# A change to a kernel

A Trainium2 kernel in Tile. Each change is traced through the code before it is run; then its result is given, and at the end why.

## The inputs

From the reference program:

~~~python
D_MODEL = 1024
BATCH = 1
SEQ = 512
DEPTH = 1
GRID_W = 64
CTX_LEN = 256
N_MIX_GROUPS = 4
D_GROUP = D_MODEL // N_MIX_GROUPS
D_MIX = N_MIX_GROUPS * D_GROUP
A_HEADS = 4
A_QK = 32
A_V = D_GROUP // A_HEADS
Q_BLOCK = 128
ROPE_BASE = 10000.0
B_HEADS = 4
B_DIM = D_GROUP // B_HEADS
WIN_R = 8
WIN_C = 16
POOL_SIZES = (2, 4, 8, 16)
POOL_CH = D_GROUP // len(POOL_SIZES)
HY_CH = D_GROUP
HY_ORDER = 2
HY_SHORT = 3
HY_BANDS = 16
HY_EMB = 1 + 2 * HY_BANDS
HY_HIDDEN = 64
HY_SIN_FREQ = 1.0
HY_MIN_DECAY = math.log(1e-2) / 1.5
HY_MAX_DECAY = math.log(1e-2) / 0.3
D_IN = 2 * A_HEADS * 2 * A_QK + A_HEADS * A_V + 3 * B_HEADS * B_DIM + D_GROUP + (HY_ORDER + 1) * HY_CH
N_EXPERTS = 16
N_EXPERT_GROUPS = 4
TOPK_GROUPS = 1
TOP_K = 2
D_EXPERT = 512
EPS = 1e-6
kernel_name = 'hybrid_diffusion_parallel_heads_moe'
F32 = jnp.float32
_drawn_inputs = setup_inputs
def setup_inputs(seed: int = 0) -> dict:
    key = jax.random.key(seed)
    ks = iter(jax.random.split(key, 40))
    def nrm(shape, s):
        return s * jax.random.normal(next(ks), shape, F32)
    return {
        'x': nrm((BATCH, SEQ, D_MODEL), 1.0),
        'c': nrm((BATCH, D_MODEL), 1.0),
        'ctx': nrm((BATCH, CTX_LEN, D_MODEL), 1.0),
        'c_ctx': nrm((D_MODEL,), 1.0),
        'norm1_g': 1.0 + nrm((DEPTH, D_MODEL), 0.1),
        'norm2_g': 1.0 + nrm((DEPTH, D_MODEL), 0.1),
        'ada_w': nrm((DEPTH, D_MODEL, 6 * D_MODEL), 0.5 * D_MODEL ** -0.5),
        'ada_b': nrm((DEPTH, 6 * D_MODEL), 0.02),
        'w_in': nrm((DEPTH, D_MODEL, D_IN), D_MODEL ** -0.5),
        'w_out': nrm((DEPTH, D_MIX, D_MODEL), D_MIX ** -0.5),
        'a_lambda': nrm((DEPTH, 4, A_QK), 0.1),
        'a_subln_g': 1.0 + nrm((DEPTH, A_V), 0.1),
        'b_rpb': nrm((DEPTH, B_HEADS, 2 * WIN_R - 1, 2 * WIN_C - 1), 0.1),
        'pool_w': nrm((DEPTH, len(POOL_SIZES), POOL_CH, POOL_CH), POOL_CH ** -0.5),
        'pool_scale': 1.0 + nrm((DEPTH, D_GROUP), 0.1),
        'hy_short_w': nrm((DEPTH, HY_SHORT, (HY_ORDER + 1) * HY_CH), 0.5),
        'hy_short_b': nrm((DEPTH, (HY_ORDER + 1) * HY_CH), 0.02),
        'hy_f_w1': nrm((DEPTH, HY_EMB, HY_HIDDEN), HY_EMB ** -0.5),
        'hy_f_b1': nrm((DEPTH, HY_HIDDEN), 0.1),
        'hy_f_w2': nrm((DEPTH, HY_HIDDEN, HY_HIDDEN), HY_HIDDEN ** -0.5),
        'hy_f_b2': nrm((DEPTH, HY_HIDDEN), 0.1),
        'hy_f_w3': nrm((DEPTH, HY_HIDDEN, HY_ORDER * 2 * HY_CH), HY_HIDDEN ** -0.5),
        'hy_f_b3': nrm((DEPTH, HY_ORDER * 2 * HY_CH), 0.1),
        'hy_skip': nrm((DEPTH, HY_ORDER, HY_CH), 0.5),
        'router_w': nrm((D_MODEL, N_EXPERTS), D_MODEL ** -0.5),
        'router_b': nrm((N_EXPERTS,), 0.01),
        'moe_w1': nrm((DEPTH, N_EXPERTS, D_MODEL, D_EXPERT), D_MODEL ** -0.5),
        'moe_w3': nrm((DEPTH, N_EXPERTS, D_MODEL, D_EXPERT), D_MODEL ** -0.5),
        'moe_w2': nrm((DEPTH, N_EXPERTS, D_EXPERT, D_MODEL), D_EXPERT ** -0.5),
        'final_g': 1.0 + nrm((D_MODEL,), 0.1),
    }
def setup_inputs(seed=0):
    import zlib
    import numpy as np
    out = dict(_drawn_inputs(seed))
    spreads = {}
    factors = {'a_lambda': 8.0, 'b_rpb': 32.416, 'a_subln_g': 3.203, 'pool_scale': 3.227}
    for name, (base, spread) in spreads.items():
        noise = np.random.default_rng([zlib.crc32(name.encode()), seed]).standard_normal(out[name].shape)
        drawn = base * np.exp(spread * noise) if base else spread * noise
        out[name] = jnp.asarray(drawn.astype(out[name].dtype))
    for name, factor in factors.items():
        out[name] = (out[name] * factor).astype(out[name].dtype)
    return out
~~~

## The kernel

This version passes the check below. Parts that the changes do not touch are left out, as marked.

~~~python
import math
from contextlib import ExitStack
import concourse.bass as bass
import concourse.tile as tile
from concourse import mybir
from concourse._compat import with_exitstack
F32 = mybir.dt.float32
F32R = mybir.dt.float32r
I32 = mybir.dt.int32
AF = mybir.ActivationFunctionType
ALU = mybir.AluOpType
AX = mybir.AxisListType
PSUM = bass.MemoryType.PSUM
DRAM = bass.MemoryType.DRAM
S = 512
# ... lines 16 to 30 left out
C_ID, C_ROT, C_BONE, C_ONES, C_LT = 0, 128, 256, 384, 512
# ... lines 32 to 41 left out
def tile_hybrid_block(ctx, tc, ins, out):
    nc = tc.nc
    V, A, G, T, SY = nc.vector, nc.scalar, nc.gpsimd, nc.tensor, nc.sync
# ... lines 45 to 50 left out
    def classes(pool, *sizes):
        def get(shape, dt, name, bufs=None):
            n = 4 * math.prod(shape[1:])
            for size, cnt in sizes:
                if n <= size:
                    return pool.tile(shape, dt, tag=f"c{size}", name=name, bufs=cnt)
            raise ValueError(name)
        return get
# ... lines 59 to 64 left out
        T.matmul(ps, a[0], b[0], start=start, stop=False)
        T.matmul(ps, a[0], b[1], start=False, stop=False)
        T.matmul(ps, a[1], b[0], start=False, stop=stop)
# ... lines 68 to 73 left out
    dr = ctx.enter_context(tc.tile_pool(name="dr", bufs=1, space=DRAM))
    NRAW, NWH = 2, 2
    class Weights:
        def __init__(self, srcs, ahead=2, tags=("raw",)):
            self.srcs, self.ahead, self.tags = srcs, ahead, tags
            self.raw, self.hi, self.ld, self.n = {}, {}, {}, 0
        def load(self, upto):
            for i in range(len(self.raw), min(upto, len(self.srcs))):
# ... lines 82 to 84 left out
                self.ld[i] = SY.dma_start(t, self.srcs[i][0])
                self.raw[i] = t
        def split(self, upto):
            for i in range(len(self.hi), min(upto, len(self.srcs))):
                self.load(i + 1)
                if not self.srcs[i][1]:
# ... lines 91 to 94 left out
                if len(self.srcs[i]) > 2:
                    self.srcs[i][2](self.raw[i])
                split(hi, lo, self.raw[i], self.srcs[i][1])
                self.hi[i] = [hi, lo]
        def next(self):
            self.n += 1
            return self.get(self.n - 1)
        def get(self, i):
            self.load(i + 1 + self.ahead)
            self.split(i + 1)
            if self.hi[i] is None:
                return self.raw[i]
            return self.hi[i]
    def behind(ins, first, sync=True):
        kind = mybir.DependencyClass.Sync if sync else mybir.DependencyClass.NoSync
        tc.add_manual_dep(ins.ins, first.ins.name, mybir.DependencyInfo(kind, mybir.DependencyReason.DATA),
# ... lines 111 to 127 left out
    SY.dma_start(cvec, ins["cc"])
    ca = cst.tile([128, NC_A], F32, name="ca")
    SY.dma_start(ca, ins["ca"])
    ident = ca[:, C_ID:C_ID + 128]
    rotp = ca[:, C_ROT:C_ROT + 128]
    bone = ca[:, C_BONE:C_BONE + 128]
    ones = ca[:, C_ONES:C_ONES + 128]
# ... lines 135 to 139 left out
    vec = cst.tile([128, ins["vec"].shape[1]], F32, name="vec")
    SY.dma_start(vec, ins["vec"])
# ... lines 142 to 147 left out
    G.dma_start(w1s, ins["hw1"])
    w2s = cst.tile([64, 66], F32, name="w2s")
    G.dma_start(w2s, ins["hw2"])
    epsb = cst.tile([128, 1], F32, name="epsb")
    V.memset(epsb, EPS)
    xd, cd = ins["x"], ins["ctx"]
# ... lines 154 to 161 left out
    rowd = dr.tile([4, 1024], F32, name="rowd")
# ... lines 163 to 166 left out
    def xbank(name, shape=(128, 512)):
        return psx.tile(list(shape), F32, tag="x", name=name, bufs=2)
    def jbank(name, shape=(128, 512)):
        return psx.tile(list(shape), F32, tag="j", name=name, bufs=2)
    def tbank(name, shape=(128, 512)):
        return pst.tile(list(shape), F32, tag="t", name=name, bufs=4)
    W1 = Weights([(ins["ada1"][c], None) for c in range(8)], ahead=5, tags=("raw", "wh", "wl"))
    htp, htp_s = open_pool("htp", "right")
    def hslot(i, shape, name):
        return htp.tile(shape, F32R, tag=f"h{i}", name=name, bufs=1)
# ... lines 177 to 179 left out
        A.activation(dst, ssq, AF.Sqrt, scale=1.0 / n, bias=epsb)
        V.reciprocal(dst, dst)
    def load_x(src, nt, first=None):
        xs = []
        for j in range(nt):
            t = t1.tile([128, 1024], F32, tag="xin", name="xin", bufs=6)
            d = SY.dma_start(t, src[j * 128:(j + 1) * 128, :])
            if first is not None:
                behind(d, first, False)
            xs.append(t)
# ... lines 190 to 203 left out
    SY.dma_start(zt, ins["zt"])
    w3s = fw([65, 1024], F32, "w3s")
    SY.dma_start(w3s, ins["hw3"])
    dec = fw([128, 4, 256], F32, "dec")
    SY.dma_start(dec, ins["dec"])
# ... lines 209 to 212 left out
    SY.dma_start(skp, ins["skip"].partition_broadcast(128))
    dftf = [[dftp.tile([128, 2, 4, 128], F32R, name=f"fwd{ft}{q}") for q in range(2)] for ft in range(2)]
    def sine(dst, p, bias):
        u = fw([64, 512], F32, "su")
        k = fw([64, 512], F32, "sk")
        V.tensor_scalar(u, p, bias, None, op0=ALU.add)
        V.tensor_scalar(k, u, TWO_PI_INV, MAGIC, op0=ALU.mult, op1=ALU.add)
        V.tensor_scalar(k, k, MAGIC, None, op0=ALU.subtract)
        V.scalar_tensor_tensor(u, k, -PI_A, u, op0=ALU.mult, op1=ALU.add)
        V.scalar_tensor_tensor(u, k, -PI_B, u, op0=ALU.mult, op1=ALU.add)
        V.scalar_tensor_tensor(u, k, -PI_C, u, op0=ALU.mult, op1=ALU.add)
        V.tensor_scalar(u, u, PI_MAX, -PI_MAX, op0=ALU.min, op1=ALU.max)
        A.activation(dst, u, AF.Sin)
    def filters():
        p = xbank("f1", (64, 512))
        T.matmul(p, w1s, zt, start=True, stop=True)
# ... lines 229 to 232 left out
        p = xbank("f2", (64, 512))
# ... lines 234 to 238 left out
        for n in range(2):
            hh = fw([128, 4, 2, 256], F32, "hh")
            sqs = fw([128, 2, 256], F32, "sqs")
            for j in range(4):
                p = xbank("f3")
                T.matmul(p, h2[:, j * 128:(j + 1) * 128], w3s[:, n * 512:(n + 1) * 512], start=True, stop=True)
                V.tensor_tensor(hh[:, j], p.rearrange("p (a c) -> p a c", a=2),
                                dec[:, j, None, :].to_broadcast([128, 2, 256]), op=ALU.mult)
# ... lines 247 to 250 left out
                if n == 0 and j in (1, 2):
                    for q in range(2):
                        behind(G.dma_start(dftf[j - 1][q], ins["dftf"][:, j - 1, q]), W1.ld[LD_D])
# ... lines 254 to 261 left out
            ss = xbank("ss", (128, 256))
            for dd in range(2):
                T.matmul(ss, ones, sqs[:, dd, :], start=(dd == 0), stop=(dd == 1))
# ... lines 265 to 268 left out
            for ft in range(2):
                fwd = dftf[ft]
                pk = []
                for m in range(4):
                    p = xbank("fk", (128, 256))
                    for st in range(2):
                        j = (m % 2) * 2 + st
                        mm3(p, [w[:, st, m, :] for w in fwd], [w[:, j] for w in hsp["s" if m < 2 else "d"]],
                            st == 0, st == 1)
                    if m % 2 == 0:
                        t2 = fw([128, 2, 256], F32, "fk")
                        pk.append(t2)
                    V.tensor_tensor(t2[:, m % 2], p, rn, op=ALU.mult)
                    if m == 0:
                        V.scalar_tensor_tensor(t2[:, 0], skp[:, n], 1.0 / 512.0, t2[:, 0], op0=ALU.mult, op1=ALU.add)
                    yield m % 2
                k = fw([128, 4, 256], F32, "kt")
                G.tensor_add(k[:, 0, :], pk[0][:, 0], pk[0][:, 1])
                G.tensor_add(k[:, 1, :], pk[1][:, 0], pk[1][:, 1])
                G.tensor_sub(k[:, 2, :], pk[0][:, 0], pk[0][:, 1])
                G.tensor_sub(k[:, 3, :], pk[1][:, 1], pk[1][:, 0])
# ... lines 290 to 295 stand in the diff
    sel = cst.tile([34, 2], F32, name="sel")
    V.memset(sel, 0.0)
    for q in (0, 32):
        V.tensor_copy(sel[q:q + 2], ident[q:q + 2, q:q + 2])
    adr = [t1.tile([34, 256], F32, name=f"adr{i}") for i in range(2)]
    for t in adr:
        V.memset(t, 0.0)
    def ada1():
        for c in range(8):
            wv = W1.next().rearrange("p (k n) -> p k n", k=8)
            p = jbank("ad", (34, 256))
            for k in range(8):
                q = k % 2 * 32
                T.matmul(p[q:q + 2], sl[:, k, :], wv[:, k, :], start=(k < 2), stop=(k >= 6))
# ... lines 310 to 315 left out
        V.tensor_tensor(md, pm, adab[:, :, None].to_broadcast([128, 16, 2]), op=ALU.add)
        V.tensor_scalar_add(m1, md[:, 8:16, :], 1.0)
        V.tensor_tensor(m1, m1, n1g[:, :, None].to_broadcast([128, 8, 2]), op=ALU.mult)
    def modulate(xs, vi):
        nt = len(xs)
        n = nt * 128
        for k in range(8):
            p = tbank("xt")
            for j in range(nt):
                T.transpose(p[:, j * 128:(j + 1) * 128], xs[j][:, k * 128:(k + 1) * 128], ident)
# ... lines 326 to 331 left out
            V.tensor_scalar(hf[:, :n], p[:, :n], m1[:, k, vi:vi + 1], md[:, k, vi:vi + 1], op0=ALU.mult, op1=ALU.add)
# ... lines 333 to 336 left out
        for _ in range(n):
            next(g, None)
    some(flt, 3)
    norm_x(xs_l)
    ad1 = ada1()
    some(ad1, 4)
    some(flt, 5)
    run(ad1)
    hT = [[hslot(q * 2 + i, [128, 4, 512], f"ht{q}{i}") for i in range(2)] for q in range(2)]
    hC = [hslot(4 + q, [128, 8, 256], f"hc{q}") for q in range(2)]
    xs_c = load_x(cd, 2, W1.ld[7])
    run(modulate(xs_l, 0))
    norm_x(xs_c)
# ... lines 350 to 393 stand in the diff
            t = t.rearrange("p (k n) -> p k n", k=4)
            g = gb["g1"][:, None, half * 512:(half + 1) * 512].to_broadcast([128, 4, 512])
# ... lines 396 to 402 stand in the diff
    def flush():
        while fins:
            ada_fin(*fins.pop())
    def mid(g, get):
        k = GS.index(g) + 1
# ... lines 408 to 419 stand in the diff
        return [t.rearrange("p (k n) -> p k n", k=8) for t in w]
    def proj_T(g, with_ctx, use, get=None):
        w = proj_w(g)
        for m in range(2):
            pl = jbank("pl")
            for k in range(8):
                mm3(pl, [t[:, k, m * 128:(m + 1) * 128] for t in w], [hT[q][k // 4][:, k % 4, :] for q in range(2)],
                    k == 0, k == 7)
                if k % 2 == 1:
                    yield
            pc = None
            if with_ctx:
                pc = jbank("pc", (128, 256))
# ... lines 433 to 437 left out
            if m == 0:
                mid(g, get)
            use(m, pl, pc)
    def proj_N(g, use, get):
        w = proj_w(g)
        for j in range(6):
            p = jbank("pn", (128, 256))
# ... lines 445 to 450 left out
            if j == 2:
                mid(g, get)
            use(j, p)
    mixt, put = {}, []
    def put_mix(get, kt_, src):
# ... lines 456 to 459 left out
        put.append(kt_)
        t = get([128, 2, 512], F32R, "mx")
        split(t[:, 0], t[:, 1], src)
        SY.dma_start(mixd[kt_ // 2, :, :, kt_ % 2, :], f(t[:]))
# ... lines 464 to 474 left out
    def use_aqk(dst, rope, scale=1.0):
        def use(m, pl, pc):
# ... lines 477 to 480 left out
            t = pw([128, 512], F32, "at")
# ... lines 482 to 490 left out
            for i in range(2):
                SY.dma_start(dst[i, m * 128:(m + 1) * 128, :], f(qs[:, i, :n]))
        return use
    def put_v(dst, get):
        def use(j, p):
            t = get([128, 256], F32, "bvs")
            (A.copy if j % 2 else V.tensor_copy)(t, p)
            SY.dma_start(dst[j * 128:(j + 1) * 128, :], t)
        return use
    def projA():
        rope = pw([128, 2, 512], F32, "rope")
        G.dma_start(rope, ins["rope"])
# ... lines 503 to 515 left out
    def short_conv(u, g, m, pl):
# ... lines 517 to 519 left out
        A.activation(u, hb, AF.Identity, scale=shw[:, 6 + ct:7 + ct], bias=shb[:, ct:ct + 1])
        V.scalar_tensor_tensor(u[:, 1:512], hb[:, 0:511], shw[:, ct:ct + 1], u[:, 1:512], op0=ALU.mult, op1=ALU.add)
        V.scalar_tensor_tensor(u[:, 0:511], hb[:, 1:512], shw[:, 12 + ct:13 + ct], u[:, 0:511], op0=ALU.mult,
                               op1=ALU.add)
    def tr_time(u):
        p = sbank("ut")
        uu = u.rearrange("p (s q) -> p s q", q=2)
        for j in range(4):
            T.transpose(p[:, j * 128:(j + 1) * 128], uu[:, (j % 2) * 128:(j % 2) * 128 + 128, j // 2], ident)
# ... lines 529 to 542 left out
    for par in range(2):
        for q in range(2):
            G.dma_start(dfti[par][q], ins["dfti"][:, par, q])
    def spectra(n, src, ys, n0, n1):
        for ft in range(2):
            fwd = dftf[ft]
            K = hw([128, 4, 256], F32, "kt")
            SY.dma_start(K, kspec[n, ft])
            bank = xbank if ft == 0 else sbank
            pe, po = bank("pe"), bank("po")
            for par, pp in ((0, pe), (1, po)):
                for cs in range(2):
                    for st in range(2):
                        mm3(pp[:, cs * 256:(cs + 1) * 256],
                            [w[:, st, cs * 2 + par, :] for w in fwd],
# ... lines 558 to 585 left out
            ys.append(y)
            if ft == 1:
                yield n1 - n1 // 2
    def hyconv():
# ... lines 590 to 592 left out
        for par in range(2):
            p = xbank("pz")
            gi = dfti[par]
            for st in range(2):
                for ft in range(2):
                    for cs in range(2):
                        mm3(p[:, st * 256:(st + 1) * 256],
                            [gi[q][:, ft, cs, st * 128:(st + 1) * 128] for q in range(2)],
                            [ys[ft][:, q, par * 2 + cs, :] for q in range(2)],
                            ft == 0 and cs == 0, ft == 1 and cs == 1)
# ... lines 603 to 608 left out
        for m in range(2):
            p = xbank("py")
            for par in range(2):
                for ft in range(2):
                    for cs in range(2):
                        mm3(p[:, par * 256:(par + 1) * 256],
                            [ys[ft][:, q, par * 2 + cs, m * 128:(m + 1) * 128] for q in range(2)],
                            [dfti[par][q][:, ft, cs, :] for q in range(2)],
                            ft == 0 and cs == 0, ft == 1 and cs == 1)
            o = hw([128, 512], F32, "mo")
            for par in range(2):
                V.tensor_tensor(o.rearrange("p (c q r) -> p q r c", q=2, r=8)[:, par],
                                p[:, par * 256:(par + 1) * 256].rearrange("p (r c) -> p r c", r=8),
                                x2c[:, m, :].rearrange("p (r c q) -> p q r c", r=8, q=2)[:, par], op=ALU.mult)
# ... lines 623 to 637 left out
    SY.dma_start(gb["g1"], rowd[0].partition_broadcast(128))
# ... lines 639 to 643 left out
    def attnA():
        avs = aw([128, 6, 256], F32, "av")
        SY.dma_start(avs, avd.rearrange("(j p) c -> p j c", p=128))
        tiles = [(h, qt) for h in range(4) for qt in range(4)]
        qk, ss, st = {}, {}, {}
        def load(h):
            qs = aw([96, 2, 512], F32R, "qst")
            ks = aw([96, 2, 768], F32R, "kst")
            for cmp in range(2):
                r0 = h * 64 + cmp * 32
                for i, (qi, ki) in enumerate(((0, 0), (1, 0), (0, 1))):
                    SY.dma_start(f(qs[i * 32:(i + 1) * 32, cmp, :]), qd[qi, r0:r0 + 32, :])
                    SY.dma_start(f(ks[i * 32:(i + 1) * 32, cmp, :]), kd[ki, r0:r0 + 32, :])
# ... lines 657 to 664 left out
        def av(h, qp, aT):
            po = xbank("poA", (128, 256))
# ... lines 667 to 670 left out
        def soft(ti, h, qt):
# ... lines 672 to 675 left out
            for cmp in range(2):
                s = ss.pop((h, qt, cmp))
# ... lines 678 to 680 left out
                if ti + 1 < 16:
                    scores(*tiles[ti + 1], cmp)
# ... lines 683 to 688 left out
            V.scalar_tensor_tensor(a, e[:, 1, :], l[:, 1:2], a, op0=ALU.mult, op1=ALU.add)
            prob[h, qt] = a
            yield 1
        def outp(h, qt):
            a = prob.pop((h, qt))
# ... lines 694 to 699 left out
            for g in range(2):
                n = 4 if g == 0 else 2
                p = xbank("tA", (128, n * 128))
                for i in range(n):
                    c = g * 4 + i
                    T.transpose(p[:, i * 128:(i + 1) * 128], a[:, c * 128:(c + 1) * 128], ident)
# ... lines 706 to 712 left out
            if qt == 3 and h % 2 == 1:
# ... lines 714 to 717 left out
                p = xbank("msA")
# ... lines 719 to 722 left out
                V.tensor_scalar(o2, o2, sub_g, 0.8, op0=ALU.mult, op1=ALU.mult)
# ... lines 724 to 729 left out
        for ti, (h, qt) in enumerate(tiles):
            yield from soft(ti, h, qt)
            if ti >= LAG:
                yield from outp(*tiles[ti - LAG])
        for ti in range(16 - LAG, 16):
            yield from outp(*tiles[ti])
# ... lines 736 to 749 left out
        A.activation(q, pl, AF.Copy, scale=-0.125)
# ... lines 751 to 754 left out
    G.dma_start(icn, ins["icnt"])
    pwt = cst.tile([128, 2, 128], F32, name="pwt")
    G.dma_start(pwt, ins["poolw"])
    late = []
    def use_pool(m, pl, pc):
# ... lines 760 to 770 left out
            G.tensor_add(s4[64:128, 2:527], s2[64:128, 1:526], s2[64:128, 3:528])
            G.tensor_mul(sm[64:128], s4[64:128, PAD:PAD + 512], icn[64:128, 0, :])
        else:
            G.tensor_add(s4[:, 2:527], s2[:, 1:526], s2[:, 3:528])
            G.tensor_add(s2[:, 4:525], s4[:, 2:523], s4[:, 6:527])
            G.tensor_mul(sm[0:64], s2[0:64, PAD:PAD + 512], icn[0:64, 1, :])
            G.tensor_add(s4[64:128, 8:520], s2[64:128, 4:516], s2[64:128, 12:524])
            G.tensor_mul(sm[64:128], s4[64:128, PAD:PAD + 512], icn[64:128, 1, :])
        G.tensor_sub(sm, sm, ub[:, PAD:PAD + 512])
        def fin():
            p = jbank("pp")
            T.matmul(p, pwt[:, m, :], sm, start=True, stop=True)
            o = pw([128, 512], F32, "po")
            A.activation(o.rearrange("p (c r) -> p r c", r=8), p.rearrange("p (r c) -> p r c", r=8), AF.Copy,
# ... lines 785 to 794 stand in the diff
        for i, _ in enumerate(proj_N(5, put_v(bvd, pw), pw)):
            if i in (2, 3):
                late.pop(0)()
            yield
# ... lines 799 to 805 stand in the diff
        pw_s.close()
        htp_s.close()
        rel["rt"], _s = open_pool("rt", "right")
        ctx.enter_context(_s)
        rel["r2"], rel["r2_s"] = open_pool("r2", "right")
        for g in range(2):
            mixt[g] = rel["r2"].tile([128, 2, 2, 512], F32R, tag="r2", name=f"mix{g}", bufs=2)
        for kt_ in put:
            if kt_ < 4:
                G.dma_start(f(mixt[kt_ // 2][:, :, kt_ % 2]), mixd[kt_ // 2, :, :, kt_ % 2])
        bp_, rel["bp"] = open_pool("bp", "right")
        def bw(shape, dt, name, n):
            return bp_.tile(shape, dt, tag=name, name=name, bufs=n)
        far = [bw([128, 2, 512], F32R, "bq", 1), bw([128, 2, 768], F32R, "bk", 1)]
        bvs = [(bw([128, 6, 128], F32, "bv", 2), bw([128, 3, 128], F32, "bvx", 2)) for _ in range(2)]
        b1 = [bw([128, 4, 256], F32, "bias", 2) for _ in range(2)]
        e1 = bw([128, 4, 256], F32, "eT", NET)
        o1 = bw([128, 512], F32, "oB", 2)
        tiles = [(h, qt) for h in range(4) for qt in range(4)]
        ld, sB, st = {}, {}, {}
        def load(hp):
            if hp == 0:
                bk, bq = near["bk"], near["bq"]
            else:
                bq, bk = far
                SY.dma_start(f(bk[:]), bkd)
                SY.dma_start(f(bq[:]), bqd)
            bv, bvx = bvs[hp]
            cs_ = slice(hp * 128, hp * 128 + 128)
            SY.dma_start(bv, bvd[:, cs_].rearrange("(j p) c -> p j c", p=128))
            SY.dma_start(bvx, bvd[64:448, cs_].rearrange("(j p) c -> p j c", p=128))
            ld[hp] = (bq, bk, bv, bvx)
        def load_bias(h):
            bias = b1[h] if h < 2 else bw([128, 4, 256], F32, "bias", 2)
            SY.dma_start(bias, ins["bias"][h])
            ld["b", h] = bias
        def scores(h, qt):
            bq, bk, _, _ = ld[h // 2]
            rr = slice((h % 2) * 64, (h % 2) * 64 + 64)
            p = jbank("sB")
# ... lines 846 to 854 left out
        for ti, (h, qt) in enumerate(tiles):
            if qt == LQ and h + 1 < 4:
                load_bias(h + 1)
            if ti == LT:
                load(1)
            if qt == 0 and h % 2 == 0:
                st["os"] = o1 if h == 0 else bw([128, 512], F32, "oB", 2)
            _, _, bv, bvx = ld[h // 2]
            bias = ld["b", h]
            p = sB.pop((h, qt))
            e = bw([128, 512], F32, "eB", NEB)
            ml = cst.tile([128, 4], F32, tag="ml", name="ml", bufs=6)
            V.tensor_sub(e[:, :256], p[:, :256], bias[:, qt, :])
            A.copy(e[:, 256:], p[:, 256:])
            V.tensor_reduce(ml[:, 0:1], e, axis=AX.X, op=ALU.min)
            A.activation(e, e, AF.Exp, scale=-1.0, bias=ml[:, 0:1], accum_out=ml[:, 1:2])
            V.reciprocal(ml[:, 1:2], ml[:, 1:2])
            A.activation(e, e, AF.Copy, scale=ml[:, 1:2])
            yield 1
# ... lines 874 to 886 stand in the diff
            eT = st["eT"]
            p = xbank("tB")
            for i in range(4):
                T.transpose(p[:, i * 128:(i + 1) * 128], e[:, i * 128:(i + 1) * 128], ident)
            (A.copy if ti % 2 else V.tensor_copy)(eT[:, :, qq * 128:qq * 128 + 128],
                                                  p.rearrange("p (c q) -> p c q", q=128))
            if qq == 1:
                yield 1
                qp = qt // 2
                po = xbank("poB", (128, 256))
                for i in range(2):
                    T.matmul(po, bv[:, 4 + i, :], eT[:, 2 + i, :], start=(i == 0), stop=False)
                for q2 in range(2):
# ... lines 900 to 909 left out
    def load_mix(pool, g):
        mixt[g] = pool.tile([128, 2, 2, 512], F32R, name=f"mix{g}")
        SY.dma_start(f(mixt[g][:]), mixd[g])
# ... lines 913 to 917 left out
    for n in attnA():
        acc_ += n * RATE
        while acc_ >= 1:
# ... lines 921 to 931 left out
    def wo_unit(w, half, j, kh, ks):
        p = psb.tile([128, 512], F32, tag="w", name="pw", bufs=4)
        for k in ks:
            mt = mixt[kh * 2 + k // 2]
            mm3(p, [mt[:, q, k % 2, j * 128:(j + 1) * 128] for q in range(2)],
                [w[q].rearrange("p (k n) -> p k n", k=4)[:, k, :] for q in range(2)], k == ks[0], k == ks[-1])
        xv = xl[j][:, half * 512:(half + 1) * 512]
        V.tensor_add(xv, p, xv)
    w2 = []
    def wout1():
        for g in (3, 2):
            load_mix(wd_, g)
        for j in range(4):
            SY.dma_start(xl[j], xd[j * 128:(j + 1) * 128, :])
        SY.dma_start(rw, ins["rw"])
        SY.dma_start(n2b, ins["n2g"].partition_broadcast(128))
# ... lines 948 to 950 left out
        for half in range(2):
            w = W2.next()
            for j in range(4):
                wo_unit(w, half, j, 1, (2, 3, 0, 1))
                yield
        for half in range(2):
            w2.append(W2.next())
            for j in range(4):
                wo_unit(w2[half], half, j, 0, (0, 1, 2))
# ... lines 960 to 973 left out
    def brow(i, name):
        t = we([128, 1024], F32, name)
        SY.dma_start(t, rowd[i].partition_broadcast(128))
# ... lines 977 to 979 left out
    V.scalar_tensor_tensor(mcol[:, 1], mcol[:, 1], 1.0, n2c, op0=ALU.add, op1=ALU.mult)
    rwb = we([128, 8, 16], F32, "rwb")
    V.tensor_tensor(rwb, rw, mcol[:, 0, :, None].to_broadcast([128, 8, 16]), op=ALU.mult)
# ... lines 983 to 985 left out
    p = jbank("b16", (128, 16))
    T.matmul(p, ones, rsum, start=True, stop=True)
    A.copy(b16, p)
    rw2 = rt_.tile([128, 8, 16], F32, name="rw2")
    V.tensor_tensor(rw2, rw, mcol[:, 1, :, None].to_broadcast([128, 8, 16]), op=ALU.mult)
    sh2b, sc2b = brow(1, "sh2b"), brow(2, "sc2b")
    V.scalar_tensor_tensor(sc2b, sc2b, 1.0, n2b, op0=ALU.add, op1=ALU.mult)
    plT = {}
    def rlogit(j, half):
        p = psb.tile([128, 512], F32, tag="w", name="tH", bufs=4)
        for i in range(4):
            k = half * 4 + i
            T.transpose(p[:, i * 128:(i + 1) * 128], xl[j][:, k * 128:(k + 1) * 128], ident)
        ht = we([128, 4, 128], F32, "htr")
        A.copy(ht, p.rearrange("p (c q) -> p c q", q=128))
        if half == 0:
            plT[j] = jbank("plT", (16, 128))
        for i in range(4):
            k = half * 4 + i
            T.matmul(plT[j], rw2[:, k, :], ht[:, i, :], start=(k == 0), stop=(k == 7))
    put_h = {}
    def rnorm(j):
# ... lines 1008 to 1010 left out
        A.activation(s1, xv, AF.Square, accum_out=r)
# ... lines 1012 to 1014 left out
        p = xbank("pl2", (128, 16))
        T.transpose(p, lt, ident[0:16, 0:16])
        V.scalar_tensor_tensor(lg[:, j, :], p, r, b16, op0=ALU.mult, op1=ALU.add)
        G.dma_start(xld[j * 128:(j + 1) * 128, :], xv)
        hl = we([128, 1024], F32, "hl")
        for n in range(2):
            cs_ = slice(n * 512, n * 512 + 512)
            V.scalar_tensor_tensor(hl[:, cs_], xv[:, cs_], r, sc2b[:, cs_], op0=ALU.mult, op1=ALU.mult)
# ... lines 1023 to 1026 left out
    units = [(j, half) for j in range(4) for half in range(2)]
    for n, (j, half) in enumerate(units):
        wo_unit(w2[half], half, j, 0, (3,))
        if n > 0:
            rlogit(*units[n - 1])
            if half == 0:
# ... lines 1033 to 1049 left out
    b4 = lambda t: t[:, None, :].to_broadcast([128, 4, 16])
    mx = small([128, 4, 1], "r_mx")
    V.tensor_reduce(mx, lg, axis=AX.X, op=ALU.max)
    sco = small([128, 4, 16], "r_sc")
    V.tensor_tensor(sco, lg, mx.to_broadcast([128, 4, 16]), op=ALU.subtract)
# ... lines 1055 to 1058 left out
    V.tensor_reduce(mx, sco, axis=AX.X, op=ALU.add)
    V.reciprocal(mx, mx)
    V.tensor_tensor(sco, sco, mx.to_broadcast([128, 4, 16]), op=ALU.mult)
    sel = small([128, 4, 16], "r_sel")
    V.tensor_tensor(sel, sco, b4(rbias), op=ALU.add)
# ... lines 1064 to 1069 left out
    V.tensor_reduce(fl(gs), pr, axis=AX.X, op=ALU.max)
    def ranks(dst, src, n, nm):
        t = small([128, n, 4, 2, 4], "rk" + nm)
        o = src[:, :, None, :].to_broadcast([128, n, 4, 4])
        m = src[:, :, :, None].to_broadcast([128, n, 4, 4])
        V.tensor_tensor(t[:, :, :, 0, :], o, m, op=ALU.is_equal)
        V.tensor_tensor(t[:, :, :, 1, :], o, m, op=ALU.is_gt)
        V.tensor_tensor(t[:, :, :, 0, :], t[:, :, :, 0, :], bef[:, None].to_broadcast([128, n, 4, 4]), op=ALU.mult)
# ... lines 1078 to 1085 left out
    for k in range(2):
        V.scalar_tensor_tensor(jg(oh[:, k]), jg(erk), float(k), gm.to_broadcast([128, 16, 4]), op0=ALU.is_equal,
                               op1=ALU.mult)
    M = small([128, 4, 16], "r_M")
    V.tensor_add(M, oh[:, 0], oh[:, 1])
    pc_ = xbank("pcnt", (128, 64))
    T.matmul(pc_, ones, fl(M), start=True, stop=True)
    pp_ = xbank("ppos", (128, 64))
    T.matmul(pp_, ltri, fl(M), start=True, stop=True)
# ... lines 1095 to 1098 left out
    V.scalar_tensor_tensor(key, cnt, 16.0, ekey, op0=ALU.mult, op1=ALU.add)
    cmp_ = small([128, 16, 16], "r_cmp")
    V.tensor_tensor(cmp_, key[:, None, :].to_broadcast([128, 16, 16]),
                    key[:, :, None].to_broadcast([128, 16, 16]), op=ALU.is_gt)
    rk = small([128, 16], "r_rk")
    V.tensor_reduce(rk, cmp_, axis=AX.X, op=ALU.add)
# ... lines 1105 to 1108 left out
    V.tensor_scalar(un, rk, ND_LO - 0.5, -3.0, op0=ALU.is_gt, op1=ALU.mult)
# ... lines 1110 to 1121 left out
    def place(get, base, op):
        s_ = get([128, 4, 16], F32, "p_s")
        v_ = get([128, 4, 16], F32, "p_v")
        V.scalar_tensor_tensor(s_, pos, 1.0 / 128.0, b4(base), op0=ALU.mult, op1=ALU.add)
        V.scalar_tensor_tensor(v_, pos, -1.0 / 64.0, b4(un), op0=ALU.mult, op1=op)
        V.tensor_mul(s_, s_, v_)
        t_ = get([128, 2, 4, 16], F32, "p_t")
        V.tensor_tensor(t_, oh, s_[:, None].to_broadcast([128, 2, 4, 16]), op=ALU.mult)
        sk = get([128, 8], F32, "p_sk")
        V.tensor_reduce(sk.rearrange("p (k j) -> p k j", k=2), t_, axis=AX.X, op=ALU.add)
        q_ = get([128, 8], F32, "p_q")
        V.tensor_scalar(q_, sk, MAGIC, None, op0=ALU.add)
        V.tensor_scalar(q_, q_, MAGIC, None, op0=ALU.subtract)
        r_ = get([128, 8], F32, "p_r")
        V.tensor_sub(r_, sk, q_)
        V.tensor_scalar(r_, r_, 128.0, 128.0 * HALF, op0=ALU.mult, op1=ALU.add)
        return q_, r_
    def spread(ohp, q_, r_, msk, k4, nt):
        o = V.tensor_tensor(ohp[:, k4], iota[:, None, :].to_broadcast([128, 4, 128]),
                        r_[:, k4, None].to_broadcast([128, 4, 128]), op=ALU.is_equal)
        V.tensor_tensor(msk[:, k4], iota[:, None, 0:nt].to_broadcast([128, 4, nt]),
                        q_[:, k4, None].to_broadcast([128, 4, nt]), op=ALU.is_equal)
        return o
    def lookup(p, ohp, oht, msk, val, k4, after=None, vafter=None):
        nt, nv = msk.shape[2], val.shape[2]
        o = V.tensor_tensor(oht[:, k4], msk[:, k4, None, :].to_broadcast([128, 4, nv, nt]),
                        val[:, k4, :, None].to_broadcast([128, 4, nv, nt]), op=ALU.mult)
# ... lines 1149 to 1161 left out
    pid = xbank("pid", (128, 1, NS))
# ... lines 1163 to 1167 left out
    V.tensor_scalar(ids, pid, OOB, None, op0=ALU.add)
    NXG = 2
    order = [0, 1, 2, 8, 3, 9, 10, 4, 11, 5, 12, 6, 13, 7, 14, 15]
    tiles = []
    for s in order:
        for q in range(2 if ND_LO <= s < ND_LO + ND else 1):
            col = s + q + (s > ND_LO) + (s > ND_LO + 1)
            tiles.append((s, q, s < ND_LO or s >= NE - NSM or (s == ND_LO + 1 and q == 1), col))
# ... lines 1176 to 1181 left out
        return G.indirect_dma_start(out=xg[0:rows], out_offset=None, in_=hld[:, :],
                                    in_offset=bass.IndirectOffsetOnAxis(ap=tab["ids"][0:rows, 0, tix:tix + 1], axis=0),
                                    bounds_check=511, oob_is_err=False)
# ... lines 1185 to 1188 left out
    behind(V.tensor_tensor(tt, oh, sco[:, None].to_broadcast([128, 2, 4, 16]), op=ALU.mult), crit, False)
    V.tensor_reduce(gate, tt, axis=AX.X, op=ALU.add)
# ... lines 1191 to 1193 left out
    V.tensor_tensor(gate, gate, gsum[:, None, :].to_broadcast([128, 2, 4]), op=ALU.mult)
# ... lines 1195 to 1200 left out
    pgt = jbank("pgt", (128, 2, NS))
# ... lines 1202 to 1207 left out
    behind(V.tensor_tensor(cmp_, rk[:, None, :].to_broadcast([128, 16, 16]),
                           iota[:, 0:16, None].to_broadcast([128, 16, 16]), op=ALU.is_equal), crit, False)
    V.tensor_tensor(cmp_, cmp_, iota[:, None, 0:16].to_broadcast([128, 16, 16]), op=ALU.mult)
    eos = small([128, 16], "r_eos")
    V.tensor_reduce(eos, cmp_, axis=AX.X, op=ALU.add)
# ... lines 1213 to 1215 left out
    behind(V.tensor_scalar(cap, un, -64.0, None, op0=ALU.mult), crit, False)
    cd = small([128, 16], "r_cd")
    V.tensor_sub(cd, cnt, cap)
    nx = small([128, 16], "r_nx")
    V.tensor_scalar(nx, cd, 0.5, None, op0=ALU.is_gt)
    for th in (128.5, 256.5, 384.5):
        V.scalar_tensor_tensor(nx, cd, th, nx, op0=ALU.is_gt, op1=ALU.add)
# ... lines 1223 to 1225 left out
    V.tensor_tensor_scan(xi, nx, zz, 0.0, op0=ALU.add, op1=ALU.add)
# ... lines 1227 to 1240 left out
    mw = ins["moe_w"]
    mwr = mw.rearrange("e c p n -> (e c p) n")
    g2b = rb_.tile([128, 1024], F32, tag="gb", name="g2b", bufs=1)
    SY.dma_start(g2b, rowd[3].partition_broadcast(128))
    def x_prep(xg, get, small=False):
        r = 64 if small else 128
        xT = get([128, 8, r], F32, "xT")
        for g in range(2):
            p = psm.tile([128, 4, r], F32, tag="tp", name="tpx", bufs=2)
            for i in range(4):
                k = g * 4 + i
                T.transpose(p[:, i, :], xg[0:r, k * 128:(k + 1) * 128], ident[0:r, 0:r])
# ... lines 1253 to 1257 left out
    def R(key, ins):
        rec.setdefault(key, ins)
        return ins
# ... lines 1261 to 1270 left out
    def up(st, c, w):
        if c == 0:
            tag, n = st.get("pt", ("h", 2))
# ... lines 1274 to 1278 left out
    def act(st, tix, get):
        ph = st["ph"]
        r = 128
        if st["small"]:
            r = 64
            sb = get([64, 2, 512], F32, "hsum")
# ... lines 1285 to 1288 left out
        hs = get([r, 512], F32, "hs")
        z = "z" if st is sts[-1] else "-"
        R("si" + z, A.activation(hs, ph[:, 0], AF.Silu))
        R("st" + z, V.scalar_tensor_tensor(hs, hs, tab["gsl"][0:r, tix:tix + 1], ph[:, 1], op0=ALU.mult, op1=ALU.mult))
        st["hs"] = hs
    def act_t(st, get):
        r = 64 if st["small"] else 128
        p = psm.tile([128, 4, r], F32, tag="tp", name="tph", bufs=2)
        for i in range(4):
            R("xt%d" % i + ("z" if st is sts[-1] else "-"),
              T.transpose(p[:, i, :], st["hs"][:, i * 128:(i + 1) * 128], ident[0:r, 0:r]))
        z = "z" if st is sts[-1] else "-"
        st["hx"] = get([128, 4, r], F32, "hx")
# ... lines 1302 to 1313 left out
                st["py"] = [p[:, 0], psm.tile([128, 512], F32, tag="tp", name="y1", bufs=2)]
# ... lines 1315 to 1330 left out
    def finish(st, tix, get, parts=1):
        r = 64 if st["small"] else 128
        ysb = get([r, 1024], F32, "ysb")
# ... lines 1334 to 1343 left out
        G.indirect_dma_start(out=xld[:, :],
                             out_offset=bass.IndirectOffsetOnAxis(ap=tab["ids"][0:r, 0, tix:tix + 1], axis=0),
                             in_=ysb, in_offset=None, bounds_check=511, oob_is_err=False, compute_op=ALU.add)
    AHEAD = 3
    LAST = 2
    of = lambda s: [t for t, x in enumerate(tiles) if x[0] == s]
# ... lines 1350 to 1361 left out
    for i, (t, c) in enumerate(steps):
        k = (tiles[t][0], c)
        if k not in chunks:
            chunks.append(k)
# ... lines 1366 to 1368 left out
    def paced(ins):
        if len(flight) >= 3:
            tc.add_manual_dep(ins.ins, flight[-3].ins.name,
                              mybir.DependencyInfo(mybir.DependencyClass.Sync, mybir.DependencyReason.DATA),
                              reason="loads in flight")
        flight.append(ins)
# ... lines 1375 to 1386 left out
    def load_w(t, s, c):
        if s < 2:
            src = mw[s, c]
        else:
            if s not in eids:
                eids[s] = SY.value_load(eosi[0:1, s:s + 1], min_val=0, max_val=NE - 1)
            src = mw[bass.ds(eids[s], 1), c].rearrange("e p n -> p (e n)")
        if (s, c) not in byc:
            paced(SY.dma_start(t, src))
            return
        src = mw[bass.ds(eids[s], 1), 4:6].rearrange("e c p (k n) -> p (e c) k n", k=2)
        for cs_ in cuts((s, c)):
            o = (c - 4) * 512
            for i in range(2):
                ld = SY.dma_start(k4v(t)[:, 2 * i:2 * i + 2, cs_], src[:, i, :, o + cs_.start:o + cs_.stop])
            flight.append(ld)
# ... lines 1403 to 1412 left out
    def ensure(k, i):
        while k not in raws or (len(raws) < len(chunks) and
# ... lines 1415 to 1429 left out
    V.tensor_copy(dup, ident[:, None, 0:64].to_broadcast([128, 2, 64]))
# ... lines 1431 to 1443 left out
    def dense_oh():
        t = mo_.tile([128, NDN, 512], F32R, tag="xg", name="ohd", bufs=NXG)
        for i in range(NDN):
            ohd.append(t[:, i])
# ... lines 1448 to 1450 left out
    def dense_y(st, get, n, cs):
        if n == 0:
            st["yd"] = [get([64, 1024], F32, "ysb"), get([128, 1024], F32R, "yhi")]
        for c in cs:
# ... lines 1455 to 1476 left out
    for i, (t, c) in enumerate(steps):
# ... lines 1478 to 1480 left out
        while prepped[0] < len(tiles) and first[prepped[0]] <= i + AHEAD:
# ... lines 1482 to 1503 left out
    half = lambda t, i: t[:, (i % 2) * 1024:(i % 2) * 1024 + 1024]
    big, n = [], len(chunks)
    while len(big) < 5:
        if ring[n % NS_][0] not in (rc_, wsp):
            big.append(ring_tile(n, "fin"))
        n += 1
    xvs = [half(big[j // 2], j) for j in range(4)]
    os_ = [half(big[2 + j // 2], j) for j in range(4)]
    fg = half(big[4], 0)
    r0 = [cst.tile([128, 2], F32, name=f"xr{j}") for j in range(4)]
    SY.dma_start(fg, ins["fg"].partition_broadcast(128))
    def last(skip=0):
        for j in range(4):
            o = SY.dma_start(xvs[j], xld[j * 128:(j + 1) * 128, :])
            if j == 0:
                behind(o, flight[-1], False)
        for n in range(2):
# ... lines 1521 to 1523 left out
            for j in range(4):
# ... lines 1525 to 1534 left out
                R(f"t{j}", V.scalar_tensor_tensor(o[:, H[1]], xv[:, H[1]], r, fg[:, H[1]], op0=ALU.mult, op1=ALU.mult))
                for h in H:
                    SY.dma_start(out[j * 128:(j + 1) * 128, h], o[:, h])
# ... lines 1538 to 1548 left out
    with tc.If(nxv > 0):
# ... lines 1550 to 1559 left out
        for i in range(6):
            V.tensor_scalar(wi[:, :, i], xe, 768.0, 128.0 * i, op0=ALU.mult, op1=ALU.add)
        V.tensor_tensor(wi, wi, tokid[:, 0:1, None].to_broadcast([128, NX, 6]), op=ALU.add)
# ... lines 1563 to 1565 left out
        V.tensor_sub(xb, xi, nx)
        V.scalar_tensor_tensor(xb, cap, -1.0 / 128.0, xb, op0=ALU.mult, op1=ALU.add)
# ... lines 1568 to 1572 left out
        for nm, val in (("i", vid), ("g", vg)):
# ... lines 1574 to 1579 left out
            px.append(p)
# ... lines 1581 to 1609 left out
def _consts():
# ... lines 1611 to 1637 left out
    row = (t_of // 64).astype(f32)
    col = (t_of % 64).astype(f32)
    ang = np.concatenate([row[:, None] * inv, col[:, None] * inv], axis=-1).astype(f32)
    cs = np.stack([np.cos(ang), np.sin(ang)], 0).astype(f32)
    c["rope"] = np.ascontiguousarray(cs[:, :, i % 16].transpose(2, 0, 1))
# ... lines 1643 to 1656 left out
    wo = 2 * np.pi * (2 * s + 1)[:, None] * fr[None, :] / 1024
    mats = [np.cos(we), np.cos(wo), np.sin(we), np.sin(wo), np.cos(we).T, np.sin(we).T]
# ... lines 1659 to 1667 left out
    ti = np.arange(S)
    for w in (2, 4, 8, 16):
        cnt.append(np.clip(ti + w // 2, 0, S) - np.clip(ti - w // 2, 0, S))
# ... lines 1671 to 1673 left out
def _layout(inp):
# ... lines 1675 to 1702 left out
    d["ada2"] = ada[:, 2048:].reshape(4, 2, 128, 4, 1024).transpose(3, 0, 2, 1, 4).reshape(4, 4, 128, 2048)
    d["adab2"] = g["ada_b"][0, 2048:].reshape(4, 1024)
    d["w_in"] = g["w_in"][0].reshape(8, 128, 10, 256).transpose(2, 1, 0, 3).reshape(10, 128, 2048)
    d["w_out"] = g["w_out"][0].reshape(2, 4, 128, 2, 512).transpose(3, 0, 2, 1, 4).reshape(4, 128, 2048)
# ... lines 1707 to 1752 left out
~~~

## The check

Each version is built for the chip and then run in the instruction-level simulator with its race detector on. The run must end, and the outputs must be finite and agree with the reference within bounds. A version can fail by a data race, a semaphore race, a deadlock, NaN or inf, wrong values, a read of memory that it has not written, or a refusal by the build. The simulator fills memory that was never written with NaN and refuses most reads of bytes that still belong to an earlier tile. Tile gives a tile its slot at its first write; tiles of one tag take their slots in the order in which the code first writes them, while other ready work may be reordered; a deadlock over slots is found when the kernel is built. The race detector takes semaphore waits and drains, with what follows from them, as order. Queue order serves between TensorE's matmuls and transposes, except in the row-tile case below; on another engine it does not order a compute instruction's write after an earlier compute instruction's read, whatever the distance. It also counts as data races, when nothing orders them, two engines on one PSUM bank and 32-partition quadrant, reads included; two matmuls from different row tiles of one tiling mode into one bank and quadrant; and two Pool instructions in which different Q7 cores both read or both write the same 16 partitions, the cores being counted from each operand's start partition. A wait on an engine's compute instruction covers its earlier compute instructions. Most reads of SBUF or PSUM bytes last written under another tensor's name are refused, padding included.

## Change 1, to the kernel above

~~~diff
--- before.py
+++ after.py
@@ -290,6 +290,8 @@
                 G.dma_start(kspec[n, ft], k)
     sl = cst.tile([128, 8, 2], F32, name="sl")
     A.activation(sl, cvec, AF.Silu)
+    sl32 = htp.tile([128, 8, 32], F32, name="sl32")
+    V.tensor_copy(sl32, sl[:, :, 0:1].to_broadcast([128, 8, 32]))
     pm = pst.tile([128, 16, 2], F32, tag="t", name="pm", bufs=4)
     md = cst.tile([128, 16, 2], F32, name="md")
     m1 = cst.tile([128, 8, 2], F32, name="m1")
@@ -350,44 +352,43 @@
     run(modulate(xs_c, 1))
     t1_s.close()
     sbank = tbank
-    def ada_acc(get, i):
-        acc = get([128, 1024], F32, "acc") if get else htp.tile([128, 1024], F32, tag="acc", name="acc", bufs=1)
-        G.memset(acc, 0.0)
-        SY.dma_start(acc[0:1, :], ins["adab2"][i:i + 1, :])
+    def ada_acc(i):
+        acc = htp.tile([64, 512], F32, tag="acc", name="acc", bufs=1)
+        V.memset(acc, 0.0)
+        for q in range(2):
+            SY.dma_start(acc[q * 32:q * 32 + 1, :], ins["adab2"][i:i + 1, q * 512:(q + 1) * 512])
         return acc
-    def ada_step(t, acc, c):
-        for k in range(2):
-            V.scalar_tensor_tensor(acc, t[:, k * 1024:(k + 1) * 1024], sl[:, c * 2 + k, 0:1], acc, op0=ALU.mult,
-                                   op1=ALU.add)
+    def ada_steps(cs, ts, acc):
+        p = xbank("ad2", (64, 512))
+        n = len(cs) * 2
+        for e in range(n):
+            t = ts[e // 2][:, (e % 2) * 1024:(e % 2) * 1024 + 1024]
+            w = sl32[:, cs[e // 2] * 2 + e % 2, :]
+            for q in range(2):
+                T.matmul(p[q * 32:q * 32 + 32], w, t[:, q * 512:(q + 1) * 512], start=(e == 0), stop=(e == n - 1))
+        V.tensor_add(acc, p, acc)
     mcol = cst.tile([128, 2, 8], F32, name="mcol")
     def ada_fin(i, acc):
         for q in range(2):
-            p = jbank("mr", (1, 512))
-            T.matmul(p, ones[:, 0:1], acc[:, q * 512:(q + 1) * 512], start=True, stop=True)
-            V.tensor_copy(acc[0:1, q * 512:(q + 1) * 512], p)
-        A.dma_start(rowd[i:i + 1, :], acc[0:1, :])
+            A.dma_start(rowd[i:i + 1, q * 512:(q + 1) * 512], acc[q * 32:q * 32 + 1, :])
         if i in (1, 2):
-            p = jbank("rcol", (128, 8))
-            for k in range(8):
-                T.transpose(p[:, k:k + 1], acc[0:1, k * 128:(k + 1) * 128], ident[0:1, 0:1])
-            V.tensor_copy(mcol[:, i - 1], p)
+            p = xbank("rcol", (128, 4, 2))
+            for k in range(4):
+                T.matmul(p[:, k, :], acc[:, k * 128:(k + 1) * 128], ident[0:64, 0:64:32], start=True, stop=True)
+            V.tensor_copy(mcol[:, i - 1].rearrange("p (q k) -> p k q", q=2), p)
     GS = (1, 0, 9, 7, 8, 2, 4, 6, 5, 3)
-    ADA_N = {1: 1, 0: 1, 9: 1, 7: 2, 8: 2, 2: 2, 4: 2, 6: 2, 5: 2, 3: 1}
+    ADA_N = {0: 2, 9: 2, 7: 2, 8: 2, 2: 2, 4: 2, 6: 2, 5: 2}
     ada_seq = [(i, c) for i in range(4) for c in range(4)]
     ada_at = {}
-    srcs, at = [(ins["w_in"][GS[0]], G)], {GS[0]: 0}
+    srcs, at = [(ins["w_in"][GS[0]], V)], {GS[0]: 0}
     for g, nx in zip(GS, GS[1:] + (None,)):
         if nx is not None:
             at[nx] = len(srcs)
-            srcs.append((ins["w_in"][nx], G))
+            srcs.append((ins["w_in"][nx], V))
         ada_at[g] = [ada_seq.pop(0) for _ in range(ADA_N.get(g, 0))]
         for i, c in ada_at[g]:
             at[i, c] = len(srcs)
             srcs.append((ins["ada2"][i, c], None))
-    rest = [(i, c) for i, c in ada_seq]
-    for i, c in rest:
-        at[i, c] = len(srcs)
-        srcs.append((ins["ada2"][i, c], None))
     at["wo"] = len(srcs)
     def gate_w(half):
         def go(t):
@@ -396,7 +397,7 @@
             V.tensor_tensor(t, t, g, op=ALU.mult)
         return go
     gb = {}
-    srcs += [(ins["w_out"][half * 2 + kh], G, gate_w(half)) for kh in (1, 0) for half in range(2)]
+    srcs += [(ins["w_out"][half * 2 + kh], V, gate_w(half)) for kh in (1, 0) for half in range(2)]
     W2 = Weights(srcs)
     acc_of = {}
     fins = []
@@ -408,12 +409,16 @@
         flush()
         if k < len(GS):
             W2.split(at[GS[k]] + 1)
-        for i, c in ada_at[g]:
-            if c == 0:
+        seq = list(ada_at[g])
+        while seq:
+            i = seq[0][0]
+            cs = [c for i_, c in seq if i_ == i]
+            seq = seq[len(cs):]
+            if cs[0] == 0:
                 flush()
-                acc_of[i] = ada_acc(None, i)
-            ada_step(W2.get(at[i, c]), acc_of[i], c)
-            if c == 3:
+                acc_of[i] = ada_acc(i)
+            ada_steps(cs, [W2.get(at[i, c]) for c in cs], acc_of[i])
+            if cs[-1] == 3:
                 fins.append((i, acc_of[i]))
     def proj_w(g):
         w = W2.get(at[g])
@@ -785,10 +790,6 @@
                          scale=psc[:, m:m + 1])
             put_mix(pw, 4 + m, o)
         late.append(fin)
-    a2 = lambda i: [(ins["ada2"][i, c], None) for c in range(4)]
-    ad = a2(0) + a2(1) + a2(2) + a2(3)
-    wo = [(ins["w_out"][half * 2 + kh], G) for kh in (1, 0) for half in range(2)]
-    pin = lambda g: [(ins["w_in"][g], G)]
     def projB():
         yield from proj_T(4, True, use_bk, pw)
         yield from proj_T(6, False, use_pool, pw)
@@ -799,7 +800,6 @@
         yield from proj_T(3, False, use_bq, pw)
         flush()
         W2.n = at["wo"]
-    R0, RK = 0, 1
     LQ, LT = 2, 5
     NET, NEB = 2, 5
     def attnB():
@@ -874,13 +874,6 @@
             if ti + 2 < 16:
                 scores(*tiles[ti + 2])
             yield 1
-            if rest and ti >= R0 and ti % RK == 0:
-                i, c = rest.pop(0)
-                if c == 0:
-                    acc_of[i] = ada_acc(lambda s, d, n: bw(s, d, n, 1), i)
-                ada_step(W2.get(at[i, c]), acc_of[i], c)
-                if not rest:
-                    fins.append((i, acc_of[i]))
             qq = qt % 2
             if qq == 0:
                 st["eT"] = e1 if ti == 0 else bw([128, 4, 256], F32, "eT", NET)
~~~

### Trace

1. The hunks in order.
   - Hunk 1: new tile `sl32` [128,8,32] in pool `htp`, written by VectorE from `sl`.
   - Hunk 2: `acc` shrinks from [128,1024] to [64,512], tag `acc`, one buffer. `ada_step` becomes `ada_steps`, on TensorE into `xbank("ad2")`. `ada_fin` stores two row halves and fills `mcol` by four matmuls into an x bank. `ADA_N` is redistributed, `rest` goes, and `w_in` splits move from G to V.
   - Hunk 3: the `w_out` splits move to V.
   - Hunk 4: `mid` groups the chunks.
   - Hunk 5: unused lists removed.
   - Hunk 6: `R0, RK` removed.
   - Hunk 7: the `rest` block in `attnB` removed.

2. `sl32`: who writes it, and is it alive at its last read? `V.tensor_copy(sl32, sl[:, :, 0:1].to_broadcast([128, 8, 32]))` fills all 8×32 columns right after the Silu. The source slice is [128,8,1], so the broadcast is legal. Its readers are the matmuls in `mid`, and `htp_s.close()` comes after the projections. Per partition `sl32` adds 8·32·4 = 1024 B and `acc` drops from 4096 to 2048 B, so `htp` shrinks by 1024 B net. Space closes.

3. The schedule of chunks. `ADA_N` gives 2 to each of 0, 9, 7, 8, 2, 4, 6, 5: sixteen, all of `ada_seq`. The old counts were 1+1+1+2·6+1 = 16, so `rest` was already empty and the removed `attnB` block never ran. Its `acc_of` and `fins` effects are not lost. Pairs are (0,0),(0,1) at g=0; (0,2),(0,3) at g=9; and so on to (3,2),(3,3) at g=5. No pair straddles two values of i.

4. Source indices: `srcs` starts with w_in[1] at 0, and `at[0]`=1. Group 1 has no chunks, so `at[9]`=2, then (0,0) at 3 and (0,1) at 4, `at[7]`=5. In `mid(0)`, `W2.split(at[9]+1)` reaches index 2, then `get(3)` and `get(4)`. The order stays monotone. At g=5 (k=9) `at[3]` is split, then the last two chunks are got. The order closes.

5. Can holding two raw tiles at once deadlock? `[W2.get(at[i, c]) for c in cs]` obtains tiles 3 and 4 before any read of 3, and loads run to index 6 (`ahead`=2). `NRAW` is 2 (the allocating lines are left out). If two slots serve, tile 5 waits for tile 3 and tile 6 for tile 4. Readers of 3 and 4 are matmuls that need only 3, 4, `sl32` and an x bank; nothing they need depends on 5 or 6. Both tiles fit in two slots. Tile 3 needs tile 1, which was split earlier. No cycle.

6. Can the x bank close a cycle? `ad2` and `rcol` join tag `x` with two buffers. The first write of `ad2` waits for older x tiles to be released. Older tiles such as `pe`/`po` read spectra and DFT tiles, none of which comes from `ad2`. `ad2` itself is completed and read by `V.tensor_add` inside one call with no yield, so it is not held across a generator switch. Some holders' lines are left out, but the printed ones show no dependence back. It closes.

7. The matmul arithmetic and the bank rules. For n=4: e=0..3, w = `sl32[:, cs[e//2]*2 + e%2, :]` [128,32], moving `t[:, q*512:...]` [128,512], output p[0:32] or p[32:64]. The output is 512 fp32, exactly one 2 KiB bank. `start` is set at e=0 for q=0 and again for q=1: does the second clear the first's bits? The Trainium skill's PSUM page says the zero region is the bank by the quadrants written, and groups in different quadrants are independent. K=128 for both, so there is one row tile and two column tiles. e=1 adds, e=3 stops. This closes.

8. Layout: `ada2` is [i, c, p, k·1024+n], row c·256+k·128+p, and `sl` index c·2+k with column 0 is what the old `ada_step` used. All 32 rows of a quadrant get the same full sum over p, so the old ones-matmul reduction is no longer needed.

9. `acc`: `V.memset(acc, 0.0)` covers 64×512, then DMAs put bias halves into rows 0 and 32. `V.tensor_add(acc, p, acc)` has one PSUM and one SBUF operand, both on partitions 0–63. All 64 partitions of p were written. The next pair adds on top: row 0 = bias + eight blocks, row 32 likewise for columns 512–1023. Other rows lack the bias but are finite.

10. `ada_fin`: `acc[q*32:q*32+1, :]` goes to `rowd[i, q*512:...]`, right rows. For mcol, `T.matmul(p[:, k, :], acc[:, k*128:(k+1)*128], ident[0:64, 0:64:32])` contracts 64 partitions on both sides and picks rows 0 and 32: p[m,k,q] = acc[32q, 128k+m]. That is element 512q+128k+m of the vector, column 4q+k. The copy's `"p (q k) -> p k q"` with q=2 puts it in column 4q+k, shape [128,4,2] on both sides. The old code had column k = elements 128k+m: same. Each matmul has `start=True`; clearing bits leaves earlier columns' data, and nothing accumulates afterwards. Both operands start at partition 0, and the moving step of 32 elements lies in the free dimension, so it is legal.

11. Reuse of `acc` with one buffer: `mid(9)` appends i=0 to `fins`; `mid(7)` flushes at its top, tracing all readers before the new `acc` is memset. Its slot waits for the row DMA and matmul reads. For i=3 the append is at g=5 and `mid(3)` flushes, ahead of `htp_s.close()`. No live tile is cut off.

12. Engine G→V: `split(hi, lo, raw, V)` runs elementwise work in SBUF on VectorE, legal there; the body is left out. `gate_w` multiplies on V beforehand into the same tile, which is then read on V; Tile places the waits. Removed names `a2`, `ad`, `wo`, `pin`, `R0`, `RK` have no other printed reader.

13. Forecast: the riskiest new access is the pair of open groups in one `ad2` bank with two starts, closed by their being in quadrants 0 and 1 under a single row tile. Next is the strided identity selection, whose indices match `mcol`. No printed line yields a failure, so a pass is expected; the remaining doubt lies in left-out lines for the raw tiles and the split.

Verdict before the run: it passes the check (chance of passing: 85 in 100).

### Result

The version passed the check. It also gave the right result on a Trainium2 chip.

## Why change 1 passed

A near version failed with a data race:

~~~text
PsumBankConflict: PSUM bank conflict (core 0): PE WRITE(rcol_1599) and the earlier PE WRITE(rcol_1599) both use PSUM bank 0, partitions 0-31, and nothing orders them: the earlier instruction is PE instruction #798 and engine PE is only synchronized with PE instructions through #722. PSUM collision: two Tensor Engine matmuls from different row tiles (stationary operands at SBUF partitions 0 and 32, tiling mode 32x128) write the same PSUM bank quadrant (partitions 0-127 and 0-127) without ordering. The PE array runs different row tiles of one tiling mode concurrently; on trn2 this is NRT error 1004 (PSUM_COLLISION) at 4 or more fp32 columns per matmul and silently wrong sums at 1-2 columns.
[cut]
~~~

From that version to this one:

~~~diff
--- before.py
+++ after.py
@@ -373,9 +373,8 @@
             A.dma_start(rowd[i:i + 1, q * 512:(q + 1) * 512], acc[q * 32:q * 32 + 1, :])
         if i in (1, 2):
-            p = xbank("rcol", (128, 8))
-            for k in range(8):
-                q = k // 4 * 32
-                T.transpose(p[:, k:k + 1], acc[q:q + 1, k % 4 * 128:k % 4 * 128 + 128], ident[q:q + 1, q:q + 1])
-            V.tensor_copy(mcol[:, i - 1], p)
+            p = xbank("rcol", (128, 4, 2))
+            for k in range(4):
+                T.matmul(p[:, k, :], acc[:, k * 128:(k + 1) * 128], ident[0:64, 0:64:32], start=True, stop=True)
+            V.tensor_copy(mcol[:, i - 1].rearrange("p (q k) -> p k q", q=2), p)
     GS = (1, 0, 9, 7, 8, 2, 4, 6, 5, 3)
     ADA_N = {0: 2, 9: 2, 7: 2, 8: 2, 2: 2, 4: 2, 6: 2, 5: 2}
~~~

The place most likely to break was the fill of `mcol` in `ada_fin`. The new `acc` keeps the two halves of a row on partitions 0 and 32, and both are turned into columns of one bank. The near version did this by `T.transpose(p[:, k:k + 1], acc[q:q + 1, ...], ident[q:q + 1, q:q + 1])` with `q = k // 4 * 32`. Its stationary operands therefore start at partitions 0 and 32. The message names exactly that: row tiles 0 and 32, tiling mode 32x128, both writing `rcol_1599`, partitions 0-127, unordered.

The deciding rule stands in the check, the message and the Trainium skill's PSUM page: different row tiles of one tiling mode may not write one bank and quadrant together. TensorE queue order does not cover that case.

This version runs `T.matmul(p[:, k, :], acc[:, k * 128:(k + 1) * 128], ident[0:64, 0:64:32], start=True, stop=True)`. All four matmuls contract 64 partitions from partition 0, so there is one row tile, and the identity's columns 0 and 32 pick the two halves. The copy's `"p (q k) -> p k q"` restores column 4q+k.

The `ad2` bank is safe too: every matmul there contracts 128 partitions, and its two halves go to quadrants 0 and 1. The near version on a chip: not run. This version was also right on a chip.

The trace in hindsight. The forecast was right. Step 10 decided the `mcol` fill: it notes that both operands start at partition 0 over 64 partitions and gets the column order right. It did not say that this keeps the matmuls in one row tile, the hazard that the near version met; the row-tile argument was made only for `ad2`, in step 7. Step 13 ranked `ad2` riskiest and `rcol` second.



Steps 5, 6 and 12 rested partly on left-out lines: the raw tile's slots, other holders of tag `x`, and the body of `split`. The pass settles for this build that the paired `W2.get` calls and the added x-bank users make no deadlock, and that the V splits give right values.

To carry over. When a change puts data on partitions 0 and 32 and then transposes or multiplies it into one PSUM bank and quadrant, check where each stationary operand starts: different row tiles of one tiling mode need order between them, while one contraction from partition 0 that selects by identity columns stays in one row tile.
